# A change to a kernel

A Trainium2 kernel in Tile. Each change is traced through the code before it is run; then its result is given, and at the end why.

## The inputs

From the reference program:

~~~python
D_MODEL = 1024
BATCH = 1
SEQ = 512
DEPTH = 1
POOL_WINDOWS = (2, 4, 8, 16)
POOL_GROUPS = 4
POOL_W = D_MODEL // 2
POOL_GC = POOL_W // POOL_GROUPS
HEAD_DIM = 64
B_HEADS = 8
B_W = B_HEADS * HEAD_DIM
IDX_HEADS = 8
IDX_DIM = 32
DSA_TOPK = 256
C_HEADS = 8
C_KV_GROUPS = 2
C_W = C_HEADS * HEAD_DIM
KVW = C_KV_GROUPS * HEAD_DIM
CMP_LEN = 32
CMP_STRIDE = 16
SLC_LEN = 64
SLC_N = 16
WIN = 512
FORCE_BONUS = 1e4
N_BRANCH = 3
QBLK = 128
LN_EPS = 1e-5
NEG = -1e30
ALPHA = (2 * DEPTH) ** 0.25
BETA = (8 * DEPTH) ** -0.25
IN_WIDTHS = (POOL_W, POOL_W,
             B_W, HEAD_DIM, HEAD_DIM, B_W,
             IDX_HEADS * IDX_DIM, IDX_DIM, IDX_HEADS,
             C_W, KVW, KVW, KVW, KVW, KVW, KVW,
             C_HEADS * 3, C_W,
             N_BRANCH * D_MODEL)
N_IN = sum(IN_WIDTHS)
kernel_name = "hybrid_pool_dsa_nsa_deepnorm"
_drawn_inputs = setup_inputs
def setup_inputs(seed: int = 0) -> dict:
    key = jax.random.key(seed)
    ks = jax.random.split(key, 19)
    nrm = lambda k, shape, s: jax.random.normal(k, shape, jnp.float32) * s
    L, D = DEPTH, D_MODEL
    return {
        "x": nrm(ks[0], (BATCH, SEQ, D), 1.0),
        "w_in": nrm(ks[1], (L, D, N_IN), D ** -0.5),
        "b_in": nrm(ks[2], (L, N_IN), 0.02),
        "pool_w": nrm(ks[3], (L, POOL_GROUPS, POOL_GC, POOL_GC), POOL_GC ** -0.5),
        "pool_b": nrm(ks[4], (L, POOL_GROUPS, POOL_GC), 0.02),
        "pool_scale": 1.0 + nrm(ks[5], (L, POOL_W), 0.02),
        "cmp_pos_k": nrm(ks[6], (L, CMP_LEN, HEAD_DIM), 0.1),
        "cmp_pos_v": nrm(ks[7], (L, CMP_LEN, HEAD_DIM), 0.1),
        "cmp_w1_k": nrm(ks[8], (L, CMP_LEN * HEAD_DIM, HEAD_DIM), (CMP_LEN * HEAD_DIM) ** -0.5),
        "cmp_w2_k": nrm(ks[9], (L, HEAD_DIM, HEAD_DIM), HEAD_DIM ** -0.5),
        "cmp_w1_v": nrm(ks[10], (L, CMP_LEN * HEAD_DIM, HEAD_DIM), (CMP_LEN * HEAD_DIM) ** -0.5),
        "cmp_w2_v": nrm(ks[11], (L, HEAD_DIM, HEAD_DIM), HEAD_DIM ** -0.5),
        "w_proj_a": nrm(ks[12], (L, POOL_W, D), POOL_W ** -0.5 * BETA),
        "w_proj_b": nrm(ks[13], (L, B_W, D), B_W ** -0.5 * BETA),
        "w_proj_c": nrm(ks[14], (L, C_W, D), C_W ** -0.5 * BETA),
        "w_o": nrm(ks[15], (L, D, D), D ** -0.5 * BETA),
        "ln_g": 1.0 + nrm(ks[16], (L, D), 0.02),
        "ln_b": nrm(ks[17], (L, D), 0.02),
    }
def setup_inputs(seed=0):
    import zlib
    import numpy as np
    out = dict(_drawn_inputs(seed))
    spreads = {}
    factors = {'b_in': 8.0,
     'pool_b': 8.0,
     'pool_scale': 8.0,
     'cmp_pos_k': 8.0,
     'cmp_pos_v': 8.0,
     'cmp_w1_k': 8.0,
     'cmp_w2_k': 8.0,
     'cmp_w1_v': 4.354,
     'cmp_w2_v': 4.023,
     'w_proj_b': 3.043,
     'w_proj_c': 2.923,
     'ln_g': 2.86,
     'ln_b': 2.874}
    for name, (base, spread) in spreads.items():
        noise = np.random.default_rng([zlib.crc32(name.encode()), seed]).standard_normal(out[name].shape)
        drawn = base * np.exp(spread * noise) if base else spread * noise
        out[name] = __import__('jax').numpy.asarray(drawn.astype(out[name].dtype))
    for name, factor in factors.items():
        out[name] = (out[name] * factor).astype(out[name].dtype)
    return out
~~~

## The kernel

This version passes the check below. Parts that the changes do not touch are left out, as marked.

~~~python
from contextlib import ExitStack
import concourse.bass as bass
import concourse.tile as tile
from concourse import mybir
from concourse._compat import with_exitstack
F32 = mybir.dt.float32
F32R = mybir.dt.float32r
BF = mybir.dt.bfloat16
F16 = mybir.dt.float16
AF = mybir.ActivationFunctionType
OP = mybir.AluOpType
AX = mybir.AxisListType
PSUM = bass.MemoryType.PSUM
S = 512
D = 1024
NT = S // 128
KT = D // 128
NEG = -1e30
MARK = -3e38
PSC = 2.0 ** 14
ALPHA = 2.0 ** 0.25
NV = 352
I_IQ, I_KK, I_CQ, I_KC, I_VC, I_CZ, I_BQ, I_BZ, I_AX, I_AZ, I_G = (
    1, 3, 5, 9, 10, 11, 15, 19, 23, 27, 31)
NTILES = I_G + 24
EARLY = (0, I_KK)
@with_exitstack
def trunk(ctx, tc, a, out, dbg=None):
    nc = tc.nc
    dbg = dbg or (lambda *_: None)
    cp = ctx.enter_context(tc.tile_pool(name="cp", bufs=1))
    bp = ctx.enter_context(tc.tile_pool(name="bp", bufs=1))
    sp = ctx.enter_context(tc.tile_pool(name="sp", bufs=2))
    pd = ctx.enter_context(tc.tile_pool(name="pd", bufs=2, space=PSUM))
    pm = ctx.enter_context(tc.tile_pool(name="pm", bufs=1, space=PSUM))
    pq = ctx.enter_context(tc.tile_pool(name="pq", bufs=3, space=PSUM))
    pv = ctx.enter_context(tc.tile_pool(name="pv", bufs=2, space=PSUM))
    BUFS = {"x": 8, "wst": 2, "wh": 2, "wl": 2, "s": 3, "p": 2, "pt": 2, "t": 19, "b": 6}
    def big(tag, name, dt=F32, shape=(128, 2, 512)):
        return bp.tile(list(shape), dt, tag=tag, name=name, bufs=BUFS[tag])
    def sm(name, n=8, bufs=4):
        return sp.tile([128, n], F32, tag=name, name=name, bufs=bufs)
    def dps(name):
        return pd.tile([128, 512], F32, tag="pd", name=name)
    def qps(name):
        return pq.tile([128, 512], F32, tag="pq", name=name)
    def mps(name):
        return pm.tile([128, 512], F32, tag="pm", name=name)
    def f(ap):
        return ap.bitcast(F32)
    def split(h, l, src):
        nc.scalar.activation(h, src, AF.Copy)
        nc.vector.tensor_sub(l, src, f(h))
    def mm3(ps, wh, wl, rh, rl, start, stop):
        nc.tensor.matmul(ps, wh, rh, start=start, stop=False)
        nc.tensor.matmul(ps, wh, rl, start=False, stop=False)
        nc.tensor.matmul(ps, wl, rh, start=False, stop=stop)
    def const(name):
        t = cp.tile(list(a[name].shape), F32, name=name)
        nc.sync.dma_start(t, a[name])
        return t
    POOL = [False]
    def load_w(src, n, tag="w"):
        st = big("wst", f"{tag}_st", F32, (128, 1024))
        h = big("wh", f"{tag}_h", F32R, (128, 1024))
        l = big("wl", f"{tag}_l", F32R, (128, 1024))
        with tc.high_priority():
            nc.sync.dma_start(st[:, :n], src)
            nc.scalar.activation(h[:, :n], st[:, :n], AF.Copy)
            eng = nc.gpsimd if POOL[0] else nc.vector
            eng.tensor_sub(l[:, :n], st[:, :n], f(h[:, :n]))
        return h, l
# ... lines 73 to 76 left out
    def load_x(k):
        st = xst[k // 4][:, k % 4]
        dma = nc.sync.dma_start(st, a["xT"][:, k, :])
        split(xh[k // 2][:, k % 2, :], xl[k // 2][:, k % 2, :], st)
        return dma
    def load_early(i, c, n):
        if i not in early:
            early[i] = [big(t, f"w{i}{c}", d, (128, 1024)) for t, c, d in (
                ("s", "s", F32), ("t", "h", F32R), ("t", "l", F32R))]
        s = slice(c * 1024 // n, (c + 1) * 1024 // n)
        st, h, l = early[i]
        nc.sync.dma_start(st[:, s], a["wt"][i][:, s])
        split(h[:, s], l[:, s], st[:, s])
# ... lines 90 to 97 left out
    def X(part, k, s0=0, s1=S):
        return (xh, xl)[part][k // 2][:, k % 2, s0:s1]
    bhalf = cp.tile([128, NTILES], F32, name="bhalf")
    nc.vector.tensor_scalar(bhalf, bias, 0.5, None, op0=OP.mult)
    def dense(i, m=128, s0=0, ps=None):
        wh, wl = early[i][1:] if i in early else load_w(a["wt"][i], 1024, f"w{i}")
        ps = (ps or dps)(f"d{i}")
        n = S - s0
        for k in range(KT):
            w = slice(k * 128, k * 128 + m)
            mm3(ps[:m, :n], wh[:, w], wl[:, w], X(0, k, s0), X(1, k, s0), k == 0, k == KT - 1)
            yield
        return ps[:, :n], bias[:, i:i + 1]
    def hi(dst, src, b):
        nc.scalar.activation(dst, src, AF.Identity, bias=b)
    def lo(dst, src, b, h):
        nc.vector.scalar_tensor_tensor(dst, src, b, f(h), op0=OP.add, op1=OP.subtract)
    LOW, UPP = slice(0, 64), slice(64, 128)
    def keystack(name, ps, b, r):
        o = LOW if r == UPP else UPP
        kk = big("t", name, F32R)
        with tc.high_priority():
            hi(kk[r, 0], ps[r], b[r])
            lo(kk[r, 1], ps[r], b[r], kk[r, 0])
        nc.gpsimd.tensor_copy(kk[o], f(kk[r]))
        return kk
    def keypair(g):
        ps, b = yield from dense(I_KK + g, ps=dps if g else qps)
        return [keystack(f"kk{g}{i}", ps, b, (LOW, UPP)[i]) for i in range(2)]
    def queries(i, name):
        ps, b = yield from dense(i)
        q = big("t", name, F32R)
        with tc.high_priority():
            for hh, r, o in ((0, LOW, UPP), (1, UPP, LOW)):
                hi(q[r, hh], ps[r], b[r])
                lo(q[o, hh], ps[r], b[r], q[r, hh])
        return q
    VH = cp.tile([128, NT, 320], F16, name="vh")
    VL = cp.tile([128, NT, 320], F16, name="vl")
    IW = cp.tile([128, NT, 8], F32, name="iw")
    GS = cp.tile([128, NT, 24], F32, name="gs")
    vscale = cp.tile([128, 1], F32, name="vscale")
    yscale = cp.tile([128, 1], F32, name="yscale")
    ident = cp.tile([128, 128], F32, name="ident")
    WV = []
    def values_load():
        for c in range(4):
            st = big("ppss"[c], f"wvst{c}", F32, (128, 2, NV))
            h = big("t", f"wvh{c}", F32R, (128, 2, NV))
            l = big("t", f"wvl{c}", F32R, (128, 2, NV))
            with tc.high_priority():
                nc.sync.dma_start(st, a["wve"][:, 2 * c:2 * c + 2, :])
                split(h, l, st)
            WV.append((h, l))
# ... lines 152 to 156 left out
        mx = sm("vmx", NT, 1)
# ... lines 158 to 174 left out
    VS = []
    def vscales():
        vv, mx = VS
        nc.vector.tensor_reduce(mx[:, :1], mx, AX.X, OP.max)
        vm = qps("vmt")[:, :128]
        nc.tensor.transpose(vm, mx[:, :1].to_broadcast([128, 128]), ident)
        e2 = sm("ve2", 1, 1)
        nc.vector.tensor_reduce(e2, vm, AX.X, OP.max)
        nc.vector.tensor_scalar(e2, e2, 2.0 ** -100, None, op0=OP.max)
        eb = sp.tile([128, 1], mybir.dt.uint32, name="eb", bufs=1)
        nc.vector.tensor_scalar(eb, e2.bitcast(mybir.dt.uint32), 0x7F800000, None, op0=OP.bitwise_and)
        nc.vector.reciprocal(vscale, eb.bitcast(F32))
        nc.vector.tensor_scalar(vscale, vscale, 2.0 ** 13, None, op0=OP.mult)
        nc.vector.tensor_scalar(yscale, eb.bitcast(F32), 2.0 ** -14 / PSC, None, op0=OP.mult)
        for i in range(2):
            t, v = slice(2 * i, 2 * i + 2), vv[i]
            nc.scalar.activation(VH[:, t], v[:, :, :320], AF.Copy, scale=vscale)
            nc.vector.scalar_tensor_tensor(VL[:, t], v[:, :, :320], vscale, VH[:, t], op0=OP.mult, op1=OP.subtract)
        yield
    KI = cp.tile([128, 512], F32R, name="ki")
    QI, KB, negm = [], [], {}
    def dsa_keys():
        ps, b = yield from dense(0, m=96, ps=qps)
        hi(KI[64:96], ps[64:96], b[64:96])
        lo(KI[96:128], ps[64:96], b[64:96], KI[64:96])
        nc.gpsimd.tensor_copy(KI[0:64], f(KI[64:128]))
        KB.append(keystack("kb", ps, b, LOW))
    def index_queries(i):
        ps, b = yield from dense(I_IQ + i, s0=128, ps=dps if i else qps)
        for hh in range(4):
            if hh % 2 == 0:
                q2 = big("t", f"qi{i}{hh}", F32R)
            q = q2[:, hh % 2, :384]
            r = [slice(32 * (hh ^ z), 32 * (hh ^ z) + 32) for z in range(4)]
            l, o = (r[2], r[3]) if hh % 2 == 0 else (r[3], r[2])
            nc.gpsimd.memset(f(q[o]), 0.0)
            hi(q[r[0]], ps[r[0]], b[r[0]])
            lo(q[l], ps[r[0]], b[r[0]], q[r[0]])
            hi(q[r[1]], ps[r[0]], b[r[0]])
            QI.append(q)
    def index_scores(j):
        n = (j + 1) * 128
        acc = cp.tile([128, n], F32, name=f"acc{j}")
        for h in range(8):
            ps = qps(f"is{j}{h}")[:, :n]
            nc.tensor.matmul(ps, QI[h][:, (j - 1) * 128:j * 128], KI[:, :n], start=True, stop=True)
            rel = big("b", "rel", F32, (128, 512))[:, :n]
            nc.scalar.activation(rel, ps, AF.Relu)
            if h == 0:
                nc.vector.tensor_scalar(acc, rel, IW[:, j, 0:1], None, op0=OP.mult)
            else:
                nc.vector.scalar_tensor_tensor(acc, rel, IW[:, j, h:h + 1], acc, op0=OP.mult, op1=OP.add)
            yield
        dg = acc[:, j * 128:n]
        nc.vector.tensor_add(dg, dg, cmask[:, 384:512])
        dbg(f"score{j}", acc)
        negm[j] = acc
    def topk_round(j):
        m8 = sm("m8", 8, 6)
        nc.vector.max(m8, negm[j])
        nc.vector.match_replace(negm[j], m8, negm[j], MARK)
    def topk_end(j):
        nc.vector.tensor_scalar(negm[j], negm[j], MARK, NEG, op0=OP.not_equal, op1=OP.mult)
        dbg(f"negm{j}", negm[j])
    KCH = cp.tile([128, 2, 32], F32R, name="kch")
    KCL = cp.tile([128, 2, 32], F32R, name="kcl")
    VC = [cp.tile([128, 2, 4, 64], BF, name=f"vc{p}") for p in range(3)]
    CP = {}
    def compress_in(i, nm):
        pos = const("pos" + nm)
        w1s = big("s", "w1s", F32, (128, 16, 64))
        w1h = big("t", "w1h", F32R, (128, 16, 64))
        w1l = big("t", "w1l", F32R, (128, 16, 64))
        nc.sync.dma_start(w1s, a["w1" + nm])
        split(w1h, w1l, w1s)
        ps, b = yield from dense(i)
        bk = big("s", "bk", F32, (128, 2, 31, 16))
        for g in range(2):
            r = (LOW, UPP)[g]
            for hf in range(2):
                nc.vector.scalar_tensor_tensor(
                    bk[64 * hf:64 * hf + 64, g],
                    ps[r, 16 * hf:16 * hf + 496].rearrange("p (n l) -> p n l", l=16), b[r],
                    pos[r, None, 16 * hf:16 * hf + 16].to_broadcast([64, 31, 16]),
                    op0=OP.add, op1=OP.add)
        bh = big("t", "bkh", F32R, (128, 62, 16))
        bl = big("t", "bkl", F32R, (128, 62, 16))
        split(bh, bl, bk.rearrange("p g n l -> p (g n) l"))
        CP[nm] = w1h, w1l, bh, bl
    def compress_w2(nm, m):
        w2s = big("b", "w2s", F32, (64, m))
        w2h, w2l = (cp.tile([64, m], F32R, name=n + nm) for n in ("w2h", "w2l"))
        nc.sync.dma_start(w2s, a["w2" + nm])
        split(w2h, w2l, w2s)
        return w2h, w2l
    def compress_mid(nm):
        w1h, w1l, bh, bl = CP[nm]
        ps = mps("cp" + nm)[:64, :62]
# ... lines 273 to 276 left out
        th = sp.tile([64, 62], F32, name="th", bufs=1)
        nc.scalar.activation(th, ps, AF.Tanh, scale=0.5)
        z = big("b", "hz", F32, (64, 2, 4, 32))
        nc.vector.memset(z, 0.0)
        for g in range(2):
            c = slice(31 * g, 31 * g + 31)
            nc.vector.scalar_tensor_tensor(z[:, g, :, :31], th[:, None, c].to_broadcast([64, 4, 31]), 1.0,
                                           ps[:, None, c].to_broadcast([64, 4, 31]), op0=OP.add, op1=OP.mult)
        zh = big("b", "hth", F32R, (64, 2, 4, 32))
        zl = big("b", "htl", F32R, (64, 2, 4, 32))
        split(zh, zl, z)
        CP[nm] = zh, zl
    def compress_k():
        HH, HL, w2h, w2l = CP["k"] + W2[0]
        ps = qps("kc")[:, :64].rearrange("p (g n) -> p g n", g=2)
        mm3(ps, w2h, w2l, HH[:, :, 0, :], HL[:, :, 0, :], True, True)
        nc.scalar.activation(KCH, ps, AF.Copy, scale=0.5)
        nc.vector.scalar_tensor_tensor(KCL, ps, 0.5, f(KCH), op0=OP.mult, op1=OP.subtract)
        yield
    def compress_v():
        HH, HL, w2h, w2l = CP["v"] + W2[1]
        bmask = const("bmask")
        v32 = sp.tile([128, 2, 64], F32, name="vc32", bufs=1)
        ps = qps("vc")[:, :128].rearrange("p (g d) -> p g d", g=2)
        for g in range(2):
            mm3(ps[:, g], HH[:, g].rearrange("p r n -> p (r n)"), HL[:, g].rearrange("p r n -> p (r n)"),
                w2h, w2l, True, True)
        nc.vector.tensor_scalar(v32, ps, vscale, 0.5, op0=OP.mult, op1=OP.mult)
        for p in range(3):
            v1 = sp.tile([128, 2, 64], BF, name="vc1", bufs=2)
            nc.vector.tensor_copy(v1, v32)
            if p < 2:
                nc.vector.tensor_sub(v32, v32, v1)
            for g in range(2):
                nc.vector.tensor_mul(VC[p][:, g], v1[:, g, None, :].to_broadcast([128, 4, 64]),
                                     bmask[:, :, None].to_broadcast([128, 4, 64]))
        yield
    def silu2(i, dst):
        ps, b = yield from dense(i)
        z = big("b", "z", F32, (128, 512))
        with tc.high_priority():
            nc.scalar.activation(dst, ps, AF.Tanh, scale=0.5, bias=bhalf[:, i:i + 1])
            hi(z, ps, b)
        nc.vector.scalar_tensor_tensor(dst, dst, 1.0, z, op0=OP.add, op1=OP.mult)
    class Unit:
        def __init__(self, nm, acc, j, Q, K, mask, vcol, gate, start):
            self.nm, self.acc, self.j, self.Q, self.K = nm, acc, j, Q, K
            self.mask, self.vcol, self.gate, self.start = mask, vcol, gate, start
            self.nsub = 1 if j < 2 else 2
            self.pt = None
        def front(self, u):
            nm, j, Q, K, gate = self.nm, self.j, self.Q, self.K, self.gate
            n, nk = (j + 1) * 128, j + 1
            nsub = self.nsub
            nh = 4 // nsub
            s = big("s", "s" + nm, F32, (128, nh, n))
            mx, den = sm("mx", 4), sm("den", 4)
            for i in range(nh):
                h = u * nh + i
                ps = qps("qk" + nm)[:, :n]
                q = Q[h // 2][:, h % 2, j * 128:(j + 1) * 128]
                nc.tensor.matmul(ps, q, K[:, 0, :n], start=True, stop=False)
                nc.tensor.matmul(ps, q, K[:, 1, :n], start=False, stop=True)
                nc.vector.tensor_tensor_reduce(s[:, i], ps, self.mask, 1.0, -3e38, OP.add, OP.max, mx[:, i:i + 1])
                yield
            nb = sm("nb", 4)
            nc.vector.tensor_scalar(nb[:, :nh], mx[:, :nh], -0.125, None, op0=OP.mult)
            for i in range(nh):
                nc.scalar.activation(s[:, i], s[:, i], AF.Exp, scale=0.125, bias=nb[:, i:i + 1],
                                     accum_out=den[:, i:i + 1])
            r = sm("r", 4)
            nc.vector.reciprocal(r[:, :nh], den[:, :nh])
            if gate is None:
                nc.vector.tensor_scalar(r[:, :nh], r[:, :nh], PSC, None, op0=OP.mult)
            else:
                nc.vector.tensor_mul(r[:, :nh], r[:, :nh], gate[:, u * nh:(u + 1) * nh])
            p = big("p", "p" + nm, F16, (128, 2, nh, n))
            for i in range(nh):
                nc.scalar.activation(p[:, 0, i], s[:, i], AF.Copy, scale=r[:, i:i + 1])
                self.last = nc.vector.scalar_tensor_tensor(p[:, 1, i], s[:, i], r[:, i:i + 1], p[:, 0, i],
                                                           op0=OP.mult, op1=OP.subtract)
            m = 2 * nh * nk
            if u == 0:
                self.pt = big("pt", "pt" + nm, F16, (128, nsub * m, 128))
            nc.sync.dma_start_transpose(self.pt[:, u * m:(u + 1) * m, :], p.rearrange("p z i n -> p (z i n)"))
        def back(self):
            if self.nsub == 1:
                pw = self.pt.rearrange("p (z s i k) t -> p z i k s t", z=2, s=2, i=2)
            else:
                pw = self.pt.rearrange("p (s z i k) t -> p z i k s t", s=2, z=2, i=2)
            start = self.start
            for k in range(self.j + 1):
                for z, v in ((0, VH), (0, VL), (1, VH)):
                    for hf in range(2):
                        nc.tensor.matmul(self.acc[64 * hf:64 * hf + 64], v[:, k, self.vcol:self.vcol + 64],
                                         pw[:, z, hf, k], start=start, stop=False, skip_group_check=True)
                    start = False
                yield
    def cmp_probs(g, Q):
        ps = mps("sc").rearrange("p (j h n) -> p j h n", j=4, h=4)
        for j in range(NT):
            yield
            for h in range(4):
                q = Q[h // 2][:, h % 2, j * 128:(j + 1) * 128]
                nc.tensor.matmul(ps[:, j, h, :], q, KCH[:, g, :], start=True, stop=False)
                nc.tensor.matmul(ps[:, j, h, :], q, KCL[:, g, :], start=False, stop=True)
        s = big("b", "cs", F32, (128, 4, 4, 32))
        for j in range(NT):
            nc.vector.tensor_add(s[:, j], ps[:, j], mcmp[:, j, None, :].to_broadcast([128, 4, 32]))
        sv = s.rearrange("p j h n -> p (j h) n")
        mx, den, r = sm("cmx", 16, 1), sm("cden", 16, 1), sm("cr", 16, 1)
        nc.vector.tensor_reduce(mx, sv, AX.X, OP.max)
        nc.vector.tensor_sub(sv, sv, mx[:, :, None].to_broadcast([128, 16, 32]))
        nc.scalar.activation(sv, sv, AF.Exp, scale=0.125)
        nc.vector.tensor_reduce(den, sv, AX.X, OP.add)
        nc.vector.reciprocal(r, den)
        rv = r.rearrange("p (j h) -> p j h", h=4)
        nc.vector.tensor_mul(rv, rv, GS[:, :, 12 * g:12 * g + 12:3])
        nc.vector.tensor_scalar(rv[:, 0], rv[:, 0], rowv, None, op0=OP.mult)
        nc.vector.tensor_mul(sv, sv, r[:, :, None].to_broadcast([128, 16, 32]))
        p = big("b", "cpp", F16, (128, 2, 512))
        s2 = s.rearrange("p j h n -> p (j h n)")
        nc.scalar.activation(p[:, 0], s2, AF.Copy)
        nc.vector.tensor_sub(p[:, 1], s2, p[:, 0])
        pt = sp.tile([128, 8, 128], F16, name="cpt", bufs=1)
        nc.sync.dma_start_transpose(pt, p.rearrange("p z n -> p (z n)"))
        return pt
    def cmp_av(acc, j, g, pt):
        for e in range(2):
            for z, vp in ((0, 0), (0, 1), (0, 2), (1, 0), (1, 1)):
                nc.tensor.matmul(acc[:, e, :], VC[vp][:, g, 2 * e:2 * e + 2, :].rearrange("p a d -> p (a d)"),
                                 pt[:, 4 * z + j, :], start=False, stop=False, skip_group_check=True)
    def finish(acc, j, Z, y):
        c = slice(j * 128, j * 128 + 128)
        nc.vector.scalar_tensor_tensor(y[:, :, c], acc, yscale, Z[:, :, c], op0=OP.mult, op1=OP.mult)
    def psum_acc(name):
        return pv.tile([128, 2, 128], F32, tag="pv", name=name)
    YA = []
    PL = {}
    def pool_setup():
        plw = big("b", "plw", F32, (128, 4, 128))
        nc.sync.dma_start(plw, a["pool_w"])
        pl = big("t", "plhl", F32R, (128, 2, 4, 128))
        split(pl[:, 0], pl[:, 1], plw)
        PL["w"] = pl
        for n in ("pool_b", "pool_scale", "rcnt"):
            PL[n] = const(n)
    def pool_x(g):
        w = 2 << g
        ps, b = yield from dense(I_AX + g)
# ... lines 427 to 442 left out
        split(ph[:, 0], ph[:, 1], x0)
    def pool_z(g):
        z = PL["z", g] = big("b", "za", F32, (128, 512))
        yield from silu2(I_AZ + g, z)
        nc.gpsimd.tensor_scalar(z, z, PL["pool_scale"][:, g:g + 1], 0.5, op0=OP.mult, op1=OP.mult)
    def pool_y(g):
        z = PL["z", g]
        ph = PL["x", g]
        ps = mps("pool")
        mm3(ps, PL["w"][:, 0, g], PL["w"][:, 1, g], ph[:, 0], ph[:, 1], True, True)
        yield
        nc.vector.scalar_tensor_tensor(z, ps, PL["pool_b"][:, g:g + 1], z, op0=OP.add, op1=OP.mult)
        if g % 2 == 0:
            YA.append((big("t", f"yah{g}", F32R), big("t", f"yal{g}", F32R)))
        split(YA[g // 2][0][:, g % 2], YA[g // 2][1][:, g % 2], z)
        dbg(f"ya{g}", z)
    M32 = []
    def gate_d(d, br):
        i = I_G + 3 * d + br
        ps, b = yield from dense(i)
        t = big("b", "tg", F32, (128, 512))
        with tc.high_priority():
            nc.scalar.activation(t, ps, AF.Tanh, scale=0.5, bias=bhalf[:, i:i + 1])
        return t
    def branch_d(d, br, Y, t, dst):
        wh, wl = load_w(a["wp"][br, d], 512, f"wp{br}")
        ps = dps("pp")
        for e in range(4):
            w = slice(e * 128, e * 128 + 128)
            yh, yl = Y[e // 2]
            mm3(ps, wh[:, w], wl[:, w], yh[:, e % 2], yl[:, e % 2], e == 0, e == 3)
            yield
        with tc.high_priority():
            nc.vector.scalar_tensor_tensor(dst, t, 1.0, ps, op0=OP.add, op1=OP.mult)
    tg, YS, MH, ML = {}, {}, [], []
    def merge_g(br, d):
        tg[br, d] = yield from gate_d(d, br)
    def merge(br, d):
        if d + 1 < KT:
            yield from merge_g(br, d + 1)
# ... lines 483 to 487 left out
        else:
# ... lines 489 to 491 left out
            if br == 1:
# ... lines 493 to 496 left out
                dbg(f"m{d}", m)
    def split_y(br, src):
        YS[br] = []
        for g in range(2):
            h, l = big("t", f"yh{br}{g}", F32R), big("t", f"yl{br}{g}", F32R)
            split(h, l, src[g])
            YS[br].append((h, l))
    kk, qc, qb, zc, zb, cpt = {}, {}, {}, {}, {}, {}
    YC, YB = [], []
    def gate(d, g, i, e, name):
        if e == 0:
            d[g] = big("t", name)
        yield from silu2(i, d[g][:, e])
    def f_kk(g):
        kk[g] = yield from keypair(g)
    def f_qc(g, e):
        q = yield from queries(I_CQ + 2 * g + e, f"cq{g}{e}")
        qc.setdefault(g, []).append(q)
    def f_qb(g, e):
        q = yield from queries(I_BQ + 2 * g + e, f"bq{g}{e}")
        qb.setdefault(g, []).append(q)
    def f_zc(g, e):
        yield from gate(zc, g, I_CZ + 2 * g + e, e, f"zc{g}")
    def f_zb(g, e):
        yield from gate(zb, g, I_BZ + 2 * g + e, e, f"zb{g}")
    def f_cp(g):
        cpt[g] = yield from cmp_probs(g, qc[g])
    def f_pool():
        pool_setup()
        return
        yield
    flags = set()
    class Stream:
        def __init__(self, items):
            self.items, self.cur, self.credit, self.done = list(items), None, 0.0, set()
        def step(self, n=1.0):
            self.credit += n
            while self.credit >= 1:
                if self.cur is None:
                    while self.items and isinstance(self.items[0], str) and self.items[0] in flags:
                        self.items.pop(0)
                    if not self.items or isinstance(self.items[0], str):
                        self.credit = 0
                        return False
                    self.key = self.items.pop(0)
                    self.cur = self.key[0](*self.key[1:])
                try:
                    next(self.cur)
                    self.credit -= 1
                except StopIteration:
                    self.cur = None
                    self.done.add((self.key[0].__name__, *(z for z in self.key[1:] if isinstance(z, int))))
            return True
        def until(self, *keys):
            while any(k not in self.done for k in keys):
                assert self.step(1.0), keys
        def rest(self):
            while self.step(1.0):
                pass
# ... lines 556 to 558 left out
    W2 = [compress_w2("k", 128), compress_w2("v", 64)]
    st = Stream([(dsa_keys,)])
    st2 = Stream([(f_kk, 0)])
    for n in (2, 1, 1, 1, 1, 1, 2):
        for _ in range(n):
            st.step()
        for _ in range(n):
            st2.step()
    Stream([(index_queries, 0), (f_qc, 0, 0), (index_queries, 1), (f_qc, 0, 1), (values,)]).rest()
    mcmp, rowv = const("mcmp"), const("rowv")
    POOL[0] = True
    F = Stream([(compress_in, I_KC, "k"), (vscales,), (compress_in, I_VC, "v"), (f_zc, 0, 0), (f_zc, 0, 1),
                (compress_mid, "k"), (f_qc, 1, 0), (compress_mid, "v"), (compress_k,),
                (f_qc, 1, 1), (f_pool,), (compress_v,), (f_cp, 0),
                (pool_x, 0), (pool_x, 1), (pool_z, 0), (pool_z, 1), (f_kk, 1), (pool_y, 0), (pool_y, 1), (f_zc, 1, 0),
                (pool_x, 2), (pool_x, 3), (f_zc, 1, 1), (pool_z, 2), (pool_z, 3), (pool_y, 2), (f_cp, 1),
                (f_qb, 0, 0), (pool_y, 3), (merge_g, 0, 0), "c0"] +
               [(merge, 0, d) for d in range(4)] +
               [(f_qb, 0, 1), (f_zb, 0, 0), (f_zb, 0, 1)] +
               [(merge, 0, d) for d in range(4, KT)] +
               [(merge_g, 2, 0), "c1", (f_qb, 1, 0), (f_qb, 1, 1), (f_zb, 1, 0), (f_zb, 1, 1)] +
               [(merge, 2, d) for d in range(KT)])
    ix = Stream([(index_scores, j) for j in (1, 2, 3)])
    while ix.step():
        F.step(1.5)
    rounds = [(topk_round, j) for _ in range(16) for j in (1, 2, 3)] + [(topk_end, j) for j in (1, 2, 3)]
    tkn = [0.0]
    def tk(n):
        tkn[0] += n
        while rounds and tkn[0] >= 1:
            tkn[0] -= 1
            fn, j = rounds.pop(0)
            fn(j)
    work = []
    for g in range(2):
        for j in (3, 2, 1, 0):
            for br in range(2):
                work.append(("c", g, j, br))
    for g in range(2):
        for j in range(NT):
            work.append(("b", g, j, 0))
    LAG = 2
    backs = []
    accs = {}
    nsub = 0
    def tick(n):
        F.step(n)
    def flush(limit):
        while backs and backs[0][0] <= limit:
            _, un, w = backs.pop(0)
            if limit == 1000:
                tick(8)
            kind, g, j, br = w
            for _ in un.back():
                tick(RATE[kind] * 0.1)
            if kind == "b":
                F.until(("f_zb", g, 0), ("f_zb", g, 1))
                finish(un.acc, j, zb[g], YB[g])
            elif br == 1:
                F.until(("f_cp", g), ("compress_v",), ("f_zc", g, 0), ("f_zc", g, 1))
                cmp_av(un.acc, j, g, cpt[g])
                finish(un.acc, j, zc[g], YC[g])
                if j == 0:
                    flags.add(f"c{g}")
                    if g == 1:
                        split_y(2, YC)
    RATE = {"c": 11.0, "b": 10.0}
    for w in work:
        kind, g, j, br = w
        if kind == "c":
            if br == 0:
                accs[w[:3]] = psum_acc(f"yc{g}{j}")
            F.until(*([("f_kk", g)] if g else []), *([("f_qc", g, e) for e in range(2)] if g else []))
            if j == 3 and br == 0:
                YC.append(big("t", f"yc{g}"))
            gv = GS[:, j, :].rearrange("p (h b) -> p h b", b=3)
            un = Unit(f"c{g}{j}{br}", accs[w[:3]], j, qc[g], kk[g][br], cmask[:, (3 - j) * 128:],
                      64 + 128 * br + 64 * g, gv[:, 4 * g:4 * g + 4, 1 + br], br == 0)
        else:
            F.until(("f_qb", g, 0), ("f_qb", g, 1))
            if j == 0:
                YB.append(big("t", f"yb{g}"))
            if j:
                tk(100)
            un = Unit(f"b{g}{j}", psum_acc(f"yb{g}{j}"), j, qb[g], KB[0], cmask[:, 384:] if j == 0 else negm[j],
                      0, None, True)
        for u in range(un.nsub):
            for _ in un.front(u):
                tick(RATE[kind] * 0.6 / (4 // un.nsub))
            with tc.issue_after(un.last.ins):
                tk(2.3)
            nsub += 1
            tick(RATE[kind] * 0.15)
            flush(nsub - LAG)
        backs.append((nsub, un, w))
    flush(1000)
    F.rest()
    POOL[0] = False
    split_y(1, YB)
    WO = [[], []]
    def load_wo(hf, c, tag):
        h, l = big(tag, f"woh{hf}{c}", F32R), big(tag, f"wol{hf}{c}", F32R)
        st = big("wst", "wo_st", F32)
        nc.sync.dma_start(st, a["wo"][hf, c])
        split(h, l, st)
        WO[hf].append((h, l))
        return
        yield
    R = [(merge_g, 1, 0)]
# ... lines 668 to 679 left out
    for c in range(4):
        for _ in load_wo(1, c, "x"):
            pass
    def wo_mm(ps, hf, t, k0, k1):
        c = slice(t * 128, (t + 1) * 128)
        for k in range(k0, k1):
            wh, wl = WO[hf][k // 2]
            mm3(ps, MH[k // 4][:, k % 4, c], ML[k // 2][:, k % 2, c], wh[:, k % 2], wl[:, k % 2], k == 0, k == KT - 1)
    for hf in range(2):
# ... lines 689 to 734 left out
    tiles = [np.concatenate([col["b_k"], col["i_k"], col["i_k"]])]
# ... lines 736 to 777 left out
def kernel(**inputs):
# ... lines 779 to 782 left out
    for name, v in layout(inputs).items():
        arrays[f"in_{name}_dram"] = v
        args[name] = nc.dram_tensor(f"in_{name}_dram", v.shape, mybir.dt.from_np(v.dtype), kind="ExternalInput").ap()
    out = nc.dram_tensor("out_0_dram", (S, D), F32, kind="ExternalOutput").ap()
# ... lines 787 to 791 left out
~~~

## The check

Each version is built for the chip and then run in the instruction-level simulator with its race detector on. The run must end, and the outputs must be finite and agree with the reference within bounds. A version can fail by a data race, a semaphore race, a deadlock, NaN or inf, wrong values, a read of memory that it has not written, or a refusal by the build. The simulator fills memory that was never written with NaN and refuses most reads of bytes that still belong to an earlier tile. Tile gives a tile its slot at its first write; tiles of one tag take their slots in the order in which the code first writes them, while other ready work may be reordered; a deadlock over slots is found when the kernel is built. The race detector takes semaphore waits and drains, with what follows from them, as order. Queue order serves between TensorE's matmuls and transposes, except in the row-tile case below; on another engine it does not order a compute instruction's write after an earlier compute instruction's read, whatever the distance. It also counts as data races, when nothing orders them, two engines on one PSUM bank and 32-partition quadrant, reads included; two matmuls from different row tiles of one tiling mode into one bank and quadrant; and two Pool instructions in which different Q7 cores both read or both write the same 16 partitions, the cores being counted from each operand's start partition. A wait on an engine's compute instruction covers its earlier compute instructions. Most reads of SBUF or PSUM bytes last written under another tensor's name are refused, padding included.

## Change 1, to the kernel above

~~~diff
--- before.py
+++ after.py
@@ -35,7 +35,7 @@
     pm = ctx.enter_context(tc.tile_pool(name="pm", bufs=1, space=PSUM))
     pq = ctx.enter_context(tc.tile_pool(name="pq", bufs=3, space=PSUM))
     pv = ctx.enter_context(tc.tile_pool(name="pv", bufs=2, space=PSUM))
-    BUFS = {"x": 8, "wst": 2, "wh": 2, "wl": 2, "s": 3, "p": 2, "pt": 2, "t": 19, "b": 6}
+    BUFS = {"x": 8, "wst": 2, "wh": 2, "wl": 2, "s": 3, "p": 2, "pt": 2, "t": 17, "ks": 2, "b": 6}
     def big(tag, name, dt=F32, shape=(128, 2, 512)):
         return bp.tile(list(shape), dt, tag=tag, name=name, bufs=BUFS[tag])
     def sm(name, n=8, bufs=4):
@@ -113,17 +113,20 @@
     def lo(dst, src, b, h):
         nc.vector.scalar_tensor_tensor(dst, src, b, f(h), op0=OP.add, op1=OP.subtract)
     LOW, UPP = slice(0, 64), slice(64, 128)
-    def keystack(name, ps, b, r):
+    def keystack(name, ps, b, r, kk=None):
         o = LOW if r == UPP else UPP
-        kk = big("t", name, F32R)
+        kk = big("t", name, F32R) if kk is None else kk
         with tc.high_priority():
             hi(kk[r, 0], ps[r], b[r])
             lo(kk[r, 1], ps[r], b[r], kk[r, 0])
         nc.gpsimd.tensor_copy(kk[o], f(kk[r]))
         return kk
+    KS = {}
     def keypair(g):
         ps, b = yield from dense(I_KK + g, ps=dps if g else qps)
-        return [keystack(f"kk{g}{i}", ps, b, (LOW, UPP)[i]) for i in range(2)]
+        KS[g] = big("ks", f"ks{g}", F32R, (128, 2, 544))
+        keystack(f"ks{g}", ps, b, LOW, KS[g][:, :, 32:])
+        return KS[g], keystack(f"kw{g}", ps, b, UPP)
     def queries(i, name):
         ps, b = yield from dense(i)
         q = big("t", name, F32R)
@@ -132,8 +135,7 @@
                 hi(q[r, hh], ps[r], b[r])
                 lo(q[o, hh], ps[r], b[r], q[r, hh])
         return q
-    VH = cp.tile([128, NT, 320], F16, name="vh")
-    VL = cp.tile([128, NT, 320], F16, name="vl")
+    V = cp.tile([128, NT, 5, 2, 64], F16, name="v")
     IW = cp.tile([128, NT, 8], F32, name="iw")
     GS = cp.tile([128, NT, 24], F32, name="gs")
     vscale = cp.tile([128, 1], F32, name="vscale")
@@ -188,8 +190,11 @@
         nc.vector.tensor_scalar(yscale, eb.bitcast(F32), 2.0 ** -14 / PSC, None, op0=OP.mult)
         for i in range(2):
             t, v = slice(2 * i, 2 * i + 2), vv[i]
-            nc.scalar.activation(VH[:, t], v[:, :, :320], AF.Copy, scale=vscale)
-            nc.vector.scalar_tensor_tensor(VL[:, t], v[:, :, :320], vscale, VH[:, t], op0=OP.mult, op1=OP.subtract)
+            v = v[:, :, :320].rearrange("p t (s d) -> p t s d", d=64)
+            nc.scalar.activation(V[:, t, :, 0], v, AF.Copy, scale=vscale)
+            for z in range(2):
+                nc.vector.scalar_tensor_tensor(V[:, 2 * i + z, :, 1], v[:, z], vscale, V[:, 2 * i + z, :, 0],
+                                               op0=OP.mult, op1=OP.subtract)
         yield
     KI = cp.tile([128, 512], F32R, name="ki")
     QI, KB, negm = [], [], {}
@@ -210,7 +215,7 @@
             nc.gpsimd.memset(f(q[o]), 0.0)
             hi(q[r[0]], ps[r[0]], b[r[0]])
             lo(q[l], ps[r[0]], b[r[0]], q[r[0]])
-            hi(q[r[1]], ps[r[0]], b[r[0]])
+            nc.scalar.activation(q[r[1]], f(q[r[0]]), AF.Copy)
             QI.append(q)
     def index_scores(j):
         n = (j + 1) * 128
@@ -238,7 +243,8 @@
         dbg(f"negm{j}", negm[j])
     KCH = cp.tile([128, 2, 32], F32R, name="kch")
     KCL = cp.tile([128, 2, 32], F32R, name="kcl")
-    VC = [cp.tile([128, 2, 4, 64], BF, name=f"vc{p}") for p in range(3)]
+    VCA = cp.tile([128, 2, 4, 2, 64], BF, name="vca")
+    VCB = cp.tile([128, 2, 4, 64], BF, name="vcb")
     CP = {}
     def compress_in(i, nm):
         pos = const("pos" + nm)
@@ -292,7 +298,11 @@
         mm3(ps, w2h, w2l, HH[:, :, 0, :], HL[:, :, 0, :], True, True)
         nc.scalar.activation(KCH, ps, AF.Copy, scale=0.5)
         nc.vector.scalar_tensor_tensor(KCL, ps, 0.5, f(KCH), op0=OP.mult, op1=OP.subtract)
+        compressed_keys(0)
         yield
+    def compressed_keys(g):
+        for z, k in enumerate((KCH, KCL)):
+            nc.gpsimd.tensor_copy(KS[g][:, z, :32], f(k[:, g]))
     def compress_v():
         HH, HL, w2h, w2l = CP["v"] + W2[1]
         bmask = const("bmask")
@@ -308,7 +318,7 @@
             if p < 2:
                 nc.vector.tensor_sub(v32, v32, v1)
             for g in range(2):
-                nc.vector.tensor_mul(VC[p][:, g], v1[:, g, None, :].to_broadcast([128, 4, 64]),
+                nc.vector.tensor_mul(VCB[:, g] if p == 2 else VCA[:, g, :, p], v1[:, g, None, :].to_broadcast([128, 4, 64]),
                                      bmask[:, :, None].to_broadcast([128, 4, 64]))
         yield
     def silu2(i, dst):
@@ -319,9 +329,9 @@
             hi(z, ps, b)
         nc.vector.scalar_tensor_tensor(dst, dst, 1.0, z, op0=OP.add, op1=OP.mult)
     class Unit:
-        def __init__(self, nm, acc, j, Q, K, mask, vcol, gate, start):
+        def __init__(self, nm, acc, j, Q, K, mask, vs, gate, cmp=None):
             self.nm, self.acc, self.j, self.Q, self.K = nm, acc, j, Q, K
-            self.mask, self.vcol, self.gate, self.start = mask, vcol, gate, start
+            self.mask, self.vs, self.gate, self.cmp = mask, vs, gate, cmp
             self.nsub = 1 if j < 2 else 2
             self.pt = None
         def front(self, u):
@@ -331,13 +341,25 @@
             nh = 4 // nsub
             s = big("s", "s" + nm, F32, (128, nh, n))
             mx, den = sm("mx", 4), sm("den", 4)
+            cmp = self.cmp
+            if cmp and u == 0:
+                cmp.begin(j, Q, K)
             for i in range(nh):
                 h = u * nh + i
-                ps = qps("qk" + nm)[:, :n]
                 q = Q[h // 2][:, h % 2, j * 128:(j + 1) * 128]
-                nc.tensor.matmul(ps, q, K[:, 0, :n], start=True, stop=False)
-                nc.tensor.matmul(ps, q, K[:, 1, :n], start=False, stop=True)
-                nc.vector.tensor_tensor_reduce(s[:, i], ps, self.mask, 1.0, -3e38, OP.add, OP.max, mx[:, i:i + 1])
+                ps = qps("qk" + nm)
+                if cmp and j < NT - 1:
+                    c, w = 32, slice(0, n + 32)
+                elif cmp:
+                    c, w = 0, slice(32, n + 32)
+                else:
+                    c, w = 0, slice(0, n)
+                for z in range(2):
+                    nc.tensor.matmul(ps[:, :c + n], q, K[:, z, w], start=z == 0, stop=z == 1)
+                nc.vector.tensor_tensor_reduce(s[:, i], ps[:, c:c + n], self.mask, 1.0, -3e38, OP.add, OP.max,
+                                               mx[:, i:i + 1])
+                if c:
+                    cmp.score(h, ps[:, :32])
                 yield
             nb = sm("nb", 4)
             nc.vector.tensor_scalar(nb[:, :nh], mx[:, :nh], -0.125, None, op0=OP.mult)
@@ -355,62 +377,79 @@
                 nc.scalar.activation(p[:, 0, i], s[:, i], AF.Copy, scale=r[:, i:i + 1])
                 self.last = nc.vector.scalar_tensor_tensor(p[:, 1, i], s[:, i], r[:, i:i + 1], p[:, 0, i],
                                                            op0=OP.mult, op1=OP.subtract)
+            if cmp and u == nsub - 1:
+                cmp.probs()
             m = 2 * nh * nk
             if u == 0:
                 self.pt = big("pt", "pt" + nm, F16, (128, nsub * m, 128))
             nc.sync.dma_start_transpose(self.pt[:, u * m:(u + 1) * m, :], p.rearrange("p z i n -> p (z i n)"))
-        def back(self):
+        def back(self, first):
             if self.nsub == 1:
-                pw = self.pt.rearrange("p (z s i k) t -> p z i k s t", z=2, s=2, i=2)
+                pw = self.pt.rearrange("p (z h k) t -> p z k h t", z=2, h=4)
+                pw = [[pw[:, z, k] for z in range(2)] for k in range(self.j + 1)]
+                acc = self.acc
             else:
-                pw = self.pt.rearrange("p (s z i k) t -> p z i k s t", s=2, z=2, i=2)
-            start = self.start
+                pw = self.pt.rearrange("p (s z i k) t -> p z k s i t", s=2, z=2, i=2)
+                pw = [[pw[:, z, k] for z in range(2)] for k in range(self.j + 1)]
+                acc = self.acc.rearrange("p (s i) t -> p s i t", i=2)
             for k in range(self.j + 1):
-                for z, v in ((0, VH), (0, VL), (1, VH)):
-                    for hf in range(2):
-                        nc.tensor.matmul(self.acc[64 * hf:64 * hf + 64], v[:, k, self.vcol:self.vcol + 64],
-                                         pw[:, z, hf, k], start=start, stop=False, skip_group_check=True)
-                    start = False
+                for z in range(2):
+                    nc.tensor.matmul(acc, V[:, k, self.vs].rearrange("p z d -> p (z d)"), pw[k][z],
+                                     start=first, stop=False, skip_group_check=True)
+                    first = False
                 yield
-    def cmp_probs(g, Q):
-        ps = mps("sc").rearrange("p (j h n) -> p j h n", j=4, h=4)
-        for j in range(NT):
-            yield
+    class Compressed:
+        def __init__(self, g):
+            self.g = g
+        def begin(self, j, Q, K):
+            self.j = j
+            self.s = sp.tile([128, 4, 32], F32, name="cs", bufs=1)
+            self.mx = sm("cmx", 4, 2)
+            if j == NT - 1:
+                ps = qps("sc")[:, :128].rearrange("p (h n) -> p h n", h=4)
+                for h in range(4):
+                    q = Q[h // 2][:, h % 2, j * 128:(j + 1) * 128]
+                    for z in range(2):
+                        nc.tensor.matmul(ps[:, h], q, K[:, z, :32], start=z == 0, stop=z == 1)
+                for h in range(4):
+                    self.score(h, ps[:, h])
+        def score(self, h, ps):
+            nc.vector.tensor_tensor_reduce(self.s[:, h], ps, mcmp[:, self.j], 1.0, -3e38, OP.add, OP.max,
+                                           self.mx[:, h:h + 1])
+        def probs(self):
+            g, j, s = self.g, self.j, self.s
+            den, r = sm("cden", 4, 2), sm("cr", 4, 2)
+            nc.vector.tensor_sub(s, s, self.mx[:, :4, None].to_broadcast([128, 4, 32]))
+            nc.scalar.activation(s, s, AF.Exp, scale=0.125)
+            nc.vector.tensor_reduce(den, s, AX.X, OP.add)
+            nc.vector.reciprocal(r, den)
+            nc.vector.tensor_mul(r, r, GS[:, j, 12 * g:12 * g + 12:3])
+            if j == 0:
+                nc.vector.tensor_scalar(r, r, rowv, None, op0=OP.mult)
+            nc.vector.tensor_mul(s, s, r[:, :, None].to_broadcast([128, 4, 32]))
+            p = sp.tile([128, 2, 4, 32], F16, name="cp", bufs=1)
+            nc.scalar.activation(p[:, 0], s, AF.Copy)
+            nc.vector.tensor_sub(p[:, 1], s, p[:, 0])
+            self.pt = sp.tile([128, 2, 128], F16, name="cpt", bufs=2)
+            nc.sync.dma_start_transpose(self.pt, p.rearrange("p z h n -> p (z h n)"))
+        def back(self, acc, first):
+            g, pt = self.g, self.pt
             for h in range(4):
-                q = Q[h // 2][:, h % 2, j * 128:(j + 1) * 128]
-                nc.tensor.matmul(ps[:, j, h, :], q, KCH[:, g, :], start=True, stop=False)
-                nc.tensor.matmul(ps[:, j, h, :], q, KCL[:, g, :], start=False, stop=True)
-        s = big("b", "cs", F32, (128, 4, 4, 32))
-        for j in range(NT):
-            nc.vector.tensor_add(s[:, j], ps[:, j], mcmp[:, j, None, :].to_broadcast([128, 4, 32]))
-        sv = s.rearrange("p j h n -> p (j h) n")
-        mx, den, r = sm("cmx", 16, 1), sm("cden", 16, 1), sm("cr", 16, 1)
-        nc.vector.tensor_reduce(mx, sv, AX.X, OP.max)
-        nc.vector.tensor_sub(sv, sv, mx[:, :, None].to_broadcast([128, 16, 32]))
-        nc.scalar.activation(sv, sv, AF.Exp, scale=0.125)
-        nc.vector.tensor_reduce(den, sv, AX.X, OP.add)
-        nc.vector.reciprocal(r, den)
-        rv = r.rearrange("p (j h) -> p j h", h=4)
-        nc.vector.tensor_mul(rv, rv, GS[:, :, 12 * g:12 * g + 12:3])
-        nc.vector.tensor_scalar(rv[:, 0], rv[:, 0], rowv, None, op0=OP.mult)
-        nc.vector.tensor_mul(sv, sv, r[:, :, None].to_broadcast([128, 16, 32]))
-        p = big("b", "cpp", F16, (128, 2, 512))
-        s2 = s.rearrange("p j h n -> p (j h n)")
-        nc.scalar.activation(p[:, 0], s2, AF.Copy)
-        nc.vector.tensor_sub(p[:, 1], s2, p[:, 0])
-        pt = sp.tile([128, 8, 128], F16, name="cpt", bufs=1)
-        nc.sync.dma_start_transpose(pt, p.rearrange("p z n -> p (z n)"))
-        return pt
-    def cmp_av(acc, j, g, pt):
-        for e in range(2):
-            for z, vp in ((0, 0), (0, 1), (0, 2), (1, 0), (1, 1)):
-                nc.tensor.matmul(acc[:, e, :], VC[vp][:, g, 2 * e:2 * e + 2, :].rearrange("p a d -> p (a d)"),
-                                 pt[:, 4 * z + j, :], start=False, stop=False, skip_group_check=True)
+                for z in range(2):
+                    nc.tensor.matmul(acc[:, h], VCA[:, g, h].rearrange("p z d -> p (z d)"), pt[:, z],
+                                     start=first and z == 0, stop=False, skip_group_check=True)
+                nc.tensor.matmul(acc[:64, h], VCB[:, g, h], pt[:, 0], start=False, stop=False, skip_group_check=True)
     def finish(acc, j, Z, y):
         c = slice(j * 128, j * 128 + 128)
-        nc.vector.scalar_tensor_tensor(y[:, :, c], acc, yscale, Z[:, :, c], op0=OP.mult, op1=OP.mult)
+        av = acc.rearrange("p (e i) t -> p i e t", i=2)
+        m = sp.tile([128, 2, 128], F32, name="fin", bufs=1)
+        for i, r, o in ((0, LOW, UPP), (1, UPP, LOW)):
+            nc.vector.tensor_scalar(m[r], av[o, i], yscale[o], None, op0=OP.mult)
+        for i, r in enumerate((LOW, UPP)):
+            nc.vector.scalar_tensor_tensor(m[r], av[r, i], yscale[r], m[r], op0=OP.mult, op1=OP.add)
+        nc.gpsimd.tensor_mul(y[:, :, c], m, Z[:, :, c])
     def psum_acc(name):
-        return pv.tile([128, 2, 128], F32, tag="pv", name=name)
+        return pv.tile([128, 4, 128], F32, tag="pv", name=name)
     YA = []
     PL = {}
     def pool_setup():
@@ -509,6 +548,8 @@
         yield from silu2(i, d[g][:, e])
     def f_kk(g):
         kk[g] = yield from keypair(g)
+        if g:
+            compressed_keys(g)
     def f_qc(g, e):
         q = yield from queries(I_CQ + 2 * g + e, f"cq{g}{e}")
         qc.setdefault(g, []).append(q)
@@ -519,8 +560,6 @@
         yield from gate(zc, g, I_CZ + 2 * g + e, e, f"zc{g}")
     def f_zb(g, e):
         yield from gate(zb, g, I_BZ + 2 * g + e, e, f"zb{g}")
-    def f_cp(g):
-        cpt[g] = yield from cmp_probs(g, qc[g])
     def f_pool():
         pool_setup()
         return
@@ -567,11 +606,11 @@
     Stream([(index_queries, 0), (f_qc, 0, 0), (index_queries, 1), (f_qc, 0, 1), (values,)]).rest()
     mcmp, rowv = const("mcmp"), const("rowv")
     POOL[0] = True
-    F = Stream([(compress_in, I_KC, "k"), (vscales,), (compress_in, I_VC, "v"), (f_zc, 0, 0), (f_zc, 0, 1),
-                (compress_mid, "k"), (f_qc, 1, 0), (compress_mid, "v"), (compress_k,),
-                (f_qc, 1, 1), (f_pool,), (compress_v,), (f_cp, 0),
+    F = Stream([(compress_in, I_KC, "k"), (vscales,), (f_zc, 0, 0), (compress_in, I_VC, "v"), (compress_mid, "k"),
+                (f_zc, 0, 1), (compress_k,), (f_qc, 1, 0), (compress_mid, "v"),
+                (f_qc, 1, 1), (f_pool,), (compress_v,),
                 (pool_x, 0), (pool_x, 1), (pool_z, 0), (pool_z, 1), (f_kk, 1), (pool_y, 0), (pool_y, 1), (f_zc, 1, 0),
-                (pool_x, 2), (pool_x, 3), (f_zc, 1, 1), (pool_z, 2), (pool_z, 3), (pool_y, 2), (f_cp, 1),
+                (pool_x, 2), (pool_x, 3), (f_zc, 1, 1), (pool_z, 2), (pool_z, 3), (pool_y, 2),
                 (f_qb, 0, 0), (pool_y, 3), (merge_g, 0, 0), "c0"] +
                [(merge, 0, d) for d in range(4)] +
                [(f_qb, 0, 1), (f_zb, 0, 0), (f_zb, 0, 1)] +
@@ -599,7 +638,7 @@
             work.append(("b", g, j, 0))
     LAG = 2
     backs = []
-    accs = {}
+    accs, cmps = {}, {}
     nsub = 0
     def tick(n):
         F.step(n)
@@ -609,14 +648,15 @@
             if limit == 1000:
                 tick(8)
             kind, g, j, br = w
-            for _ in un.back():
+            if kind == "c":
+                F.until(("vscales",), ("compress_v",), ("f_zc", g, 0), ("f_zc", g, 1))
+            for _ in un.back(br == 0):
                 tick(RATE[kind] * 0.1)
             if kind == "b":
                 F.until(("f_zb", g, 0), ("f_zb", g, 1))
                 finish(un.acc, j, zb[g], YB[g])
             elif br == 1:
-                F.until(("f_cp", g), ("compress_v",), ("f_zc", g, 0), ("f_zc", g, 1))
-                cmp_av(un.acc, j, g, cpt[g])
+                cmps[g, j].back(un.acc, False)
                 finish(un.acc, j, zc[g], YC[g])
                 if j == 0:
                     flags.add(f"c{g}")
@@ -628,12 +668,14 @@
         if kind == "c":
             if br == 0:
                 accs[w[:3]] = psum_acc(f"yc{g}{j}")
-            F.until(*([("f_kk", g)] if g else []), *([("f_qc", g, e) for e in range(2)] if g else []))
+            F.until(("compress_k",), *([("f_kk", g)] if g else []), *([("f_qc", g, e) for e in range(2)] if g else []))
             if j == 3 and br == 0:
                 YC.append(big("t", f"yc{g}"))
             gv = GS[:, j, :].rearrange("p (h b) -> p h b", b=3)
+            if br == 0:
+                cmps[g, j] = Compressed(g)
             un = Unit(f"c{g}{j}{br}", accs[w[:3]], j, qc[g], kk[g][br], cmask[:, (3 - j) * 128:],
-                      64 + 128 * br + 64 * g, gv[:, 4 * g:4 * g + 4, 1 + br], br == 0)
+                      1 + 2 * br + g, gv[:, 4 * g:4 * g + 4, 1 + br], None if br else cmps[g, j])
         else:
             F.until(("f_qb", g, 0), ("f_qb", g, 1))
             if j == 0:
@@ -641,7 +683,7 @@
             if j:
                 tk(100)
             un = Unit(f"b{g}{j}", psum_acc(f"yb{g}{j}"), j, qb[g], KB[0], cmask[:, 384:] if j == 0 else negm[j],
-                      0, None, True)
+                      0, None)
         for u in range(un.nsub):
             for _ in un.front(u):
                 tick(RATE[kind] * 0.6 / (4 // un.nsub))
~~~

### Trace

1. Hunks in diff order:
- `BUFS`: tag "t" goes 19 to 17, and a new tag "ks" has 2.
- `keystack` takes an optional target; `keypair` puts the first stack in `KS[g]` (128, 2, 544) at columns 32 on.
- `VH`/`VL` become one `V` [128, 4, 5, 2, 64]; `vscales` writes it.
- `index_queries`: the second copy reads `q[r[0]]`, not PSUM.
- `VC` becomes `VCA`/`VCB`; `compressed_keys` fills `KS[g][:, z, :32]`.
- `Unit` scores compressed and selected keys in one matmul; `back` has 128 output rows.
- `cmp_probs`/`cmp_av` become class `Compressed`.
- `finish` sums row halves through `fin`; `psum_acc` becomes [128, 4, 128].
- The order of `F`, the `until` keys and `flush` change.

2. Space. "t" gives back 2 × 4096 = 8192 bytes; "ks" takes 2 × 2 × 544 × 4 = 8704. `V` is 4 × 640 × 2 = 5120, the size of `VH` plus `VL`. `VCA` and `VCB` are 2048 + 1024, as the three `VC`. `cs` 512, `cp` 512, `fin` 1024, `cpt` 2 × 512 against 2048; the small statistics tiles shrink. Net growth is near 1.5 KiB. The visible big tags total 180 KiB and the visible rest about 25 KiB before the change, but some tiles stand in left-out lines, so the total cannot be formed. A small risk of a refusal stays.

3. PSUM: pd 2, pm 1, pq 3, pv 2 make 8 banks. `[128, 4, 128]` fp32 is 2048 bytes, one bank. It fits exactly.

4. Do 17 "t" slots suffice? Before `values`: wv 8, `kb`, `kw0`, QI 4, cq 2 make 16. In the index loop: `kb`, `kw0`, QI 4, cq 2 make 8; `compress_in` k adds 4 (12), `zc0` 13, `compress_in` v 17. That is full, but nothing more is asked before `compress_mid` k ends the life of four. The new order helps: `f_qc(1,0)` now comes after that.

5. Next peak, at `f_qb(0,0)`, after `pool_y(2)` and before `pool_y(3)`, taking all of group 0 as live: `kb`, `kw0`, cq0 2, `zc0`, `yc0`, cq1 2, `plhl`, one `ph`, `kw1`, YA 4, `zc1` make 16, and `qb00` 17. This assumes one "t" tile for each `pool_x`, whose lines are partly left out; the passing code by the same count reaches 19 of 19, and its two extra are the first stacks of both groups, now in "ks". Should `yc1` be wanted, group 0's fronts have ended, and `kw0` and cq0 go. Later: `kb`, qb0 2, `zb0`, `yb0`, yh/yl 4, qb1 2, `zb1`, `yb1` make 13, and with the four `M32` tiles 17. The "ks" tag has two tiles for two slots. No cycle shows.

6. Are the first 32 columns of `KS` written before a read? `compress_k` calls `compressed_keys(0)` after `KCH` and `KCL`; the first unit is preceded by `F.until(("compress_k",), ...)`. For g=1, `f_kk` calls it after `keypair`, and `compress_k` stands earlier in `F`. `f_kk(0)` runs 9 steps, 8 yields and the end, so `KS[0]` exists. Both halves of `KCH` hold the compressed key since `w2h` for k has m=128, so `[hi; lo]` of q meets the same rows as in the removed `cmp_probs`.

7. Slices in `front`. j=0: n=128, c=32, w=0:160. j=2: n=384, 416 columns, within 512. j=3: c=0, w=32:544, 512 columns; the compressed scores go in `begin` to a separate bank. For br=1, `cmp` is None, K is `kw` with 512 columns, w=0:n. The `sc` bank opens four groups one after another, each start/stop pair finished before the next start; the Trainium skill's PSUM page says a start clears bits and not data, so earlier heads stay.

8. Softmax: `tensor_tensor_reduce` adds `mcmp[:, j]` and takes the maximum per head, as the add and reduce before. A fully masked row gives exp(0)=1, den 32, and j=0 multiplies by `rowv`. `GS[:, j, 12g:12g+12:3]` has 4 columns, matching `r`.

9. `cpt` has 2 slots. Subunits: j=3 br1 ends at 4, flushed after 6; the j=2 tile is written at 6, the j=1 tile at 9, after the j=3 tile's last read in program order. The j=0 tile comes at 11, and j=2's back ran at 10. `cs`, `cp` and `fin` with one buffer are produced and consumed before the next is asked for.

10. `back` for nsub=1: p is (z, i, k) blocks, and `"p (z h k) t -> p z k h t"` matches, 4 × 128 columns. nsub=2: blocks run s, z, i, k; `pw[:, z, k]` is [s, i, t], head 2s+i, and `acc` splits likewise. Is a moving operand with three free dims legal? The SBUF page names 4-D operand layouts, which leaves room. The STT on `V` is cut per `z` to two free dims. The first matmul covers all 512 columns with start, so every later add meets set bits; br=1 and `cmps` pass False.

11. Column index: 64 + 128·br + 64·g becomes 1 + 2·br + g, and 0 for b. Rows 0-63 of `acc` hold VH products, 64-127 VL; the extra VL·p_lo term is a gain in precision. `VCA[:, g, h]` masked by `bmask` picks head h's 32 rows of `pt`; `VCB` adds the third part to rows 0-63.

12. `finish`: heads 2e+i. For i=0, `m[LOW]` takes `av[UPP, 0]`, then adds `av[LOW, 0]`; for i=1 the reverse. All of `m` is written. Each Vector op has one PSUM tensor input; the SBUF operands of the second op start in one quadrant. The Pool multiply reads `m` and `Z` in SBUF only, all from partition 0, hence legal, and its neighbours that touch the same bytes are other engines, ordered by Tile's waits.

13. `V` is written in `vscales` before any `back`: `F.until(("vscales",), ("compress_v",), ...)` precedes it. The f_zc keys for g=1 stand before the "c0" marker, so `until` does not assert.

14. `index_queries`: `q[r[0]]` is already rounded to F32R, so copying it gives the same value; ScalarE writes 32 partitions at a 32-multiple as `hi` did. Pool copies in `keystack` (columns 32 on) and `compressed_keys` (columns 0-31) touch disjoint bytes of `KS`, so their different core starts do not meet on the same bytes.

15. Weighing: no certain fault is found. The tight point is the 17 slots of "t" (deadlock), with space next. The riskiest new access is the read of `K[:, z, 0:n+32]`, closed by `F.until(("compress_k",), ...)` and by `compressed_keys(g)` in `f_kk`. The forecast is a pass.

Verdict before the run: it passes the check (chance of passing: 80 in 100).

### Result

The version passed the check.

## Why change 1 passed

A near version deadlocked:

~~~text
DeadlockException: Deadlock detected!
Tile cpv_1000 (needed by I-1001, InstMatmult from kernel.py::55) is waiting for a slot of tag 'pm' of pool 'pm' (bufs=1); all of that tag's slots are held by sc_937.
Tile w24_h_1267 (needed by I-1270, InstActivation from kernel.py::69) is waiting for a slot of tag 'wh' of pool 'bp' (bufs=2); all of that tag's slots are held by w23_h_1192, w8_h_1077.
Tile w28_st_1417 (needed by I-1420, InstDMACopy from kernel.py::68) is waiting for a slot of tag 'wst' of pool 'bp' (bufs=2); all of that tag's slots are held by w24_st_1266, w27_st_1344.
If the tiles on a line above must be live at the same time, raise bufs= for their tag or give some of them another tag.
[cut]
~~~

From that version to this one:

~~~diff
--- before.py
+++ after.py
@@ -344,5 +344,5 @@
             cmp = self.cmp
             if cmp and u == 0:
-                cmp.begin(j)
+                cmp.begin(j, Q, K)
             for i in range(nh):
                 h = u * nh + i
@@ -351,10 +351,6 @@
                 if cmp and j < NT - 1:
                     c, w = 32, slice(0, n + 32)
-                    psc = ps[:, :32]
                 elif cmp:
                     c, w = 0, slice(32, n + 32)
-                    psc = cmp.ps[:, h]
-                    for z in range(2):
-                        nc.tensor.matmul(psc, q, K[:, z, :32], start=z == 0, stop=z == 1)
                 else:
                     c, w = 0, slice(0, n)
@@ -363,6 +359,6 @@
                 nc.vector.tensor_tensor_reduce(s[:, i], ps[:, c:c + n], self.mask, 1.0, -3e38, OP.add, OP.max,
                                                mx[:, i:i + 1])
-                if cmp:
-                    cmp.score(h, psc)
+                if c:
+                    cmp.score(h, ps[:, :32])
                 yield
             nb = sm("nb", 4)
@@ -406,10 +402,16 @@
         def __init__(self, g):
             self.g = g
-        def begin(self, j):
+        def begin(self, j, Q, K):
             self.j = j
-            if j == NT - 1:
-                self.ps = mps("sc")[:, :128].rearrange("p (h n) -> p h n", h=4)
             self.s = sp.tile([128, 4, 32], F32, name="cs", bufs=1)
             self.mx = sm("cmx", 4, 2)
+            if j == NT - 1:
+                ps = qps("sc")[:, :128].rearrange("p (h n) -> p h n", h=4)
+                for h in range(4):
+                    q = Q[h // 2][:, h % 2, j * 128:(j + 1) * 128]
+                    for z in range(2):
+                        nc.tensor.matmul(ps[:, h], q, K[:, z, :32], start=z == 0, stop=z == 1)
+                for h in range(4):
+                    self.score(h, ps[:, h])
         def score(self, h, ps):
             nc.vector.tensor_tensor_reduce(self.s[:, h], ps, mcmp[:, self.j], 1.0, -3e38, OP.add, OP.max,
~~~

At j == 3 the combined matmul leaves no room for compressed scores: 32 + 512 columns exceed a 512-column bank, so they need their own PSUM tile. Its life was the weak point.

In the near version `begin` took `mps("sc")`, and `front` wrote and read it head by head. With `nsub = 2`, heads 0 and 1 fall in u=0 and heads 2 and 3 in u=1. After every `yield`, `tick` advances `F` by 11 × 0.6 / 2 = 3.3 steps. Only `compress_k` has been awaited for the first unit, so `F` goes on through `(f_qc, 1, 0)` to `(compress_mid, "v")`, which asks for `mps("cp" + nm)`. Tag `pm` has one slot. The message names this pair: `cpv_1000` waits while `sc_937` holds it, and `sc_937` still has later heads to serve. How the cycle closes beyond that is not in the message as printed; likely later heads stand behind the stalled work.

Here `begin` takes `qps("sc")`, issues all eight matmuls and then all four `self.score(h, ps[:, h])` with no `yield` between. No code of `F` can ask for a slot inside that life, and `sc` no longer takes `pm`. `cmp.score(h, ps[:, :32])` likewise reads its `qk` tile before the `yield`.

The deciding rule: a tile keeps its slot until its last access, so where an engine is held to the written order, as PE is by this kernel's `manual_schedule`, an instruction that needs a slot which is freed only behind a later instruction of that engine deadlocks the build.

The trace in hindsight. The forecast was right. One remark is false: step 4 says that the new order helps because `f_qc(1,0)` "now comes after that", but the old `F` also ran `(f_qc, 1, 0)` after `(compress_mid, "k")`, so nothing was gained there; the counts do not rest on it. Step 7 came nearest to the weak point: it noted that the scores "go in begin to a separate bank", but it never asked whether that tile lives across a `yield`, nor which tag `compress_mid` uses, so the main risk stayed unexamined. The counts of steps 4, 5 and 9 hold: 17 tiles at both peaks, 13 later and 17 with the `M32` tiles, and `cpt` reads ahead of reuse.

Step 5 rested on left-out lines of `pool_x`, step 2 on a total that cannot be formed, and step 10's three free dims on inference. Step 14 closed the Pool copies by disjoint bytes, while the check speaks of shared partitions. The pass settles the space, slot, operand and race doubts for the simulator; a chip was not run.

To carry over. When a generator is interleaved with other work, check for each PSUM tile whether a `yield` falls between its first write and last read, and whether the work run there asks for a slot of the same tag, above all where bufs=1.
